# A change to a kernel

A Trainium2 kernel in raw Bass. Each change is traced through the code before it is run; then its result is given, and at the end why.

## The inputs

From the reference program:

~~~python
D_MODEL = 1024
BATCH = 1
SEQ = 512
DEPTH = 1
N_META = 16
D_MIX = D_MODEL
D_SC = D_MIX // 2
D_CF = D_MIX - D_SC
N_GROUPS_SC = 8
N_GROUPS_CF = 8
SC_WIDTH = 3
CF_WIDTH = 31
D_IN = 3 * D_SC + 2 * D_CF
PEER_HEADS = 8
PEER_N_KEYS = 128
PEER_N_EXPERTS = PEER_N_KEYS * PEER_N_KEYS
PEER_D_KEY = 256
PEER_D_HALF = PEER_D_KEY // 2
PEER_TOPK = 16
PEER_CHUNK = 256
EPS = 1e-6
FFN_HIDDEN = 2816
FFN_RESIDUAL_WEIGHT = 0.5
MLA_HEADS = 8
MLA_NOPE_DIM = 64
MLA_ROPE_DIM = 32
MLA_V_DIM = 64
Q_LORA_RANK = 192
KV_LORA_RANK = 128
ROPE_THETA = 10000.0
MAX_POS_OFFSET = 1024
FOX_HEADS = 8
FOX_HEAD_DIM = 64
FOX_WIDTH = FOX_HEADS * FOX_HEAD_DIM
FOX_BF_MIN = 1.0
FOX_BF_MAX = 6.0
MLA_WIDTH = MLA_HEADS * MLA_V_DIM
Q_BLOCK = 128
RMS_EPS = 1e-6
IN_SPLIT_SIZES = (Q_LORA_RANK, KV_LORA_RANK, MLA_ROPE_DIM,
                  FOX_WIDTH, FOX_WIDTH, FOX_WIDTH, FOX_HEADS,
                  D_MODEL, D_MODEL)
IN_WIDTH = sum(IN_SPLIT_SIZES)
_drawn_inputs = setup_inputs
def setup_inputs(seed=0):
    out = dict(first_inputs(seed))
    for name, value in second_inputs(seed + 1).items():
        if name != "x":
            out[name + "_2"] = value
    return out
def setup_inputs(seed=0):
    import zlib
    import numpy as np
    out = dict(_drawn_inputs(seed))
    spreads = {}
    factors = {'cf_ln_b': 2.936,
     'out_norm_g_sc': 3.05,
     'out_norm_g_cf': 2.974,
     'norm_ffn_g': 2.762,
     'ffn1_norm_2': 6.613,
     'mix_norm_2': 8.0,
     'mla_q_lat_norm_2': 8.0,
     'mla_kv_lat_norm_2': 8.0,
     'mla_q_nope_gain_2': 8.0,
     'mla_q_rope_gain_2': 8.0,
     'mla_k_nope_gain_2': 8.0,
     'mla_k_rope_gain_2': 8.0,
     'fox_q_gain_2': 8.0,
     'fox_k_gain_2': 8.0,
     'b_gate_2': 38.303,
     'ffn2_norm_2': 19.834}
    for name, (base, spread) in spreads.items():
        noise = np.random.default_rng([zlib.crc32(name.encode()), seed]).standard_normal(out[name].shape)
        drawn = base * np.exp(spread * noise) if base else spread * noise
        out[name] = __import__('jax').numpy.asarray(drawn.astype(out[name].dtype))
    for name, factor in factors.items():
        out[name] = (out[name] * factor).astype(out[name].dtype)
    return out
~~~

## The kernel

This version passes the check below. Parts that the changes do not touch are left out, as marked.

~~~python
from contextlib import ExitStack
import numpy as np
import concourse.bass as bass
from concourse import mybir
P = 128
F = mybir.dt.float32
U = mybir.dt.uint32
I32 = mybir.dt.int32
R = mybir.dt.float32r
BF = mybir.dt.bfloat16
ALU = mybir.AluOpType
ACT = mybir.ActivationFunctionType
X = mybir.AxisListType.X
EPS = 1e-6
D = 1024
NT = 4
NEG = -3.0e38
C0 = 0.7978845608028654
MAGIC = 12582912.0
TWO_PI = 6.283185307179586
C1 = 6.28125
C2 = float(np.float32(round((TWO_PI - C1) * 2 ** 22) / 2 ** 22))
C3 = float(np.float32(TWO_PI - C1 - C2))
ROWS = {}
COLS = {}
def lay(table, items):
    at = 0
    for name, n in items:
        table[name] = (at, n)
        at += n
    return at
NROW = lay(ROWS, [("g_ffn", 1024), ("g_fin", 1024), ("qr", 32), ("kr", 32), ("bf", 8), ("inv", 16), ("iota", 16)])
NCOL = lay(COLS, [("g_mix", 8), ("sc", 12), ("cf", 124), ("cf_b", 4), ("ln_g", 4), ("ln_b", 4), ("g_sc", 4),
                  ("g_cf", 4), ("g_f1", 8), ("g_m2", 8), ("g_ql", 2), ("g_kv", 1), ("bg", 16), ("g_f2", 8),
                  ("fq", 1), ("fk", 1), ("mq", 1), ("mk", 1), ("g_fc", 8)])
CHUNKS = {}
NCHUNK = lay(CHUNKS, [("cf", 4), ("sc", 4), ("bg", 2), ("wout", 4), ("wq", 8), ("keys", 1), ("f1", 22), ("d1", 12),
                      ("lat", 2), ("fqkv", 6), ("gate", 8), ("qb", 1), ("kvb", 1), ("br", 4), ("wo", 4),
                      ("f2", 22), ("d2", 12)])
CHUNKS["wr"] = (CHUNKS["wq"][0], 8)
def chain_order(p):
    def ffn(f, d):
        return [((f, i, p), 2048) for i in range(22)] + [((d, i, p), 1024 if i % 6 == 5 else 2048) for i in range(12)]
    return (ffn("f1", "d1") + [(("lat", i, p), 4 * 360) for i in range(2)]
            + [(("fqkv", i, p), 2048) for i in range(6)] + [(("gate", 0, p), 2048)]
# ... lines 46 to 51 stand in the diff
ORDER = ([(k, 2048) for k in [("wq", 2), ("sc", 0), ("sc", 1), ("sc", 2), ("wq", 3), ("sc", 3), ("bg", 0), ("wq", 4),
                              ("bg", 1), ("wq", 5), ("wout", 0), ("wout", 2), ("wq", 6), ("wq", 7), ("wout", 1), ("wout", 3)]]
         + [(("wr", i), 2048) for i in range(8)] + chain_order("A") + chain_order("B"))
SPLIT_LATE = ("f1", "d1", "lat", "fqkv", "gate", "br", "wo", "f2", "d2")
def is_split(key):
    return key[0] in SPLIT_LATE and key[2] == "B"
class Chunk:
    def __init__(self, i, key, n, s):
        self.i, self.key, self.n, self.s, self.slot = i, key, n, s, i % 3
        self.landed = 16 * (i // 3 + 2)
W = {}
SPLITS = []
for _i, (_key, _n) in enumerate(ORDER):
    W[_key] = Chunk(_i, _key, _n, len(SPLITS) if is_split(_key) else None)
    if is_split(_key):
        SPLITS.append(W[_key])
EARLY = 0
NPAIR = 7
PAIRS = 512
HALF = 256
START_ROW = 264
PACE = ((64, 3.95), (25, 3.4), (28, 2.1), (36, 3.05), (22, 2.8), (64, 3.95), (PAIRS, 2.6))
def clock(row):
    at, left = 0.0, row - START_ROW
    if left < 0:
        return 2.6 * left
    for n, us in PACE:
        if left <= n:
            break
        at, left = at + n * us, left - n
    return at + left * us
LAST_ON_PE = PAIRS - 7
ON_PE = [i < HALF + 8 or LAST_ON_PE <= i < PAIRS - 2 for i in range(PAIRS)]
SLOTS = 16
ROUTES = ([[n + 1] for n in range(9)] + [[10, 16], [11, 17], [12, 18], [13, 19], [14, 20], [15, 21], [22],
          [23, 24], [25, 26], [27], [28, 29], [30, 31]] + [[]] * 11)
ROUTE_AT = [0] * 32
# ... lines 89 to 97 left out
PIECES = [(name, c, j) for name, n in (("cf", 4), ("sc", 4), ("bg", 2)) for c in range(n) for j in range(2)]
# ... lines 99 to 103 left out
CALLS = [(0, 1, 2), (1, 1, NT), (2, 1, NT), (0, 2, NT)] + [(h, 1, NT) for h in range(3, 8)]
# ... lines 105 to 108 left out
        self.bank, self.before, self.nth, self.after, self.when = bank, before, nth, after, when
# ... lines 110 to 112 left out
    def add(self, stage, banks, us=0.0, told=True):
# ... lines 114 to 128 left out
def plan_banks():
    p = Plan()
    p.add("norm0", [0, 1] * 5)
    p.add("w0", [4, 5, 6, 7, 2, 3, 4, 5, 6, 7])
# ... lines 133 to 166 left out
    for x in "AB":
        p.at = 6
        def ffn(f):
# ... lines 170 to 173 left out
            else:
                for stage, n in (("up", 1), ("rate", 1), ("up", 21)):
# ... lines 176 to 234 left out
class Count:
    def __init__(self):
        self.n = 0
    def up(self):
        self.n += 1
        return 1
# ... lines 241 to 246 left out
def program(nc, x, meta, wts, uv, rows, cols, pos, ident, tri, mask, out):
    with ExitStack() as ctx:
        def sb(name, shape, dt=F):
            return ctx.enter_context(nc.sbuf_tensor(name, shape, dt))
        def sem(name):
            return ctx.enter_context(nc.semaphore(name))
        B = plan_banks().uses
        bank = [ctx.enter_context(nc.psum_tensor(f"bank{i}", [P, 512], F)) for i in range(8)]
        full = [sem(f"bank{i}_full") for i in range(8)]
        outs = [sem(f"bank{i}_out") for i in range(8)]
        resid = sb("resid", [P, NT, D])
        smalls = sb("smalls", [P, 1100])
        rowt = sb("rowt", [P, NROW])
        colt = sb("colt", [P, NCOL])
        idt = sb("idt", [P, P])
        trit = sb("trit", [P, P])
        onest = sb("onest", [P, P])
        ones1 = sb("ones1", [P, P])
        idb = sb("idb", [P, P], BF)
        maskb = sb("maskb", [P, P], BF)
        maskf = sb("maskf", [P, P])
        postt = sb("postt", [P, NT], I32)
        mh = sb("mh", [P, 8])
        base = -(-nc.sbuf_base // 64) * 64
        NA = (nc.sbuf_usable_end - base) // 4 // 16 * 16
        sb("arena", [P, (nc.sbuf_top - nc.sbuf_base) // 4 - 32])
        RAW = NA - 3 * 2048
        LOW = RAW - 2 * 4096
        def ar(name, off, n, dt=F):
            assert off + n <= NA
            return nc.alloc_sbuf_tensor_at(name, [P, n], dt, offset=base + 4 * off)[:]
        def row(name):
            a, n = ROWS[name]
            return rowt[:, a:a + n]
        def col(name, i, rows_=P):
            a, n = COLS[name]
            return colt[0:rows_, a + i:a + i + 1]
        at = [0]
        def small(n):
            at[0] += n
            assert at[0] <= 1100
            return smalls[:, at[0] - n:at[0]]
        w_in = [sem(f"weights_landed{i}") for i in range(3)]
        w_hi, w_lo, w_used = sem("weights_rounded"), sem("weights_split"), sem("weights_used")
        meta_in, const_in, late_in, keys_in = sem("meta_in"), sem("const_in"), sem("late_in"), sem("keys_in")
# ... lines 292 to 298 stand in the diff
        sq_wide, rt_wide, silu_cf = sem("wide_squared"), sem("wide_root"), sem("cf_silu")
        cen, nrm, y_rs = sem("cf_centred"), sem("y_scaled"), sem("y_rate")
        y_hi = sem("y_gained")
        sc_done = sem("sc_done")
        slots_in = [sem(f"first_landed{i}") for i in range(NPAIR)]
        masks = sem("masks_made")
        ft_hi, ft_lo, h_hi, h_lo = sem("rows_rounded"), sem("rows_split"), sem("hidden_rounded"), sem("hidden_split")
        yt_hi, mt_sum, mt_hi = sem("mixer_rounded"), sem("branches_added"), sem("branches_rounded")
        pairs_in = [sem(f"pair_landed{i}") for i in range(NPAIR)]
        dotted, diagd, v_used = sem("dotted"), sem("diag_made"), sem("v_used")
        routed, topped, expd = sem("routed"), sem("top_found"), sem("gates_exp")
        g_step = sem("gate_sum_inverted")
        gated, curved, weighed = sem("gates_ready"), sem("act_gelu"), sem("weighed")
        x2_done = sem("x2_done")
        fin_sq, fin_ms, fin_rs = sem("final_squared"), sem("final_mean"), sem("final_rate")
        added, silud = sem("row_added"), sem("hidden_silu")
        lf_a, lf_b, lf_c, c_made = sem("forget_sum"), sem("forget_abs"), sem("forget_log"), sem("forget_ready")
        angled, sined = sem("angle"), sem("sine")
        lat_sq, lat_ms, lat_rs, lat_scaled = sem("lat_squared"), sem("lat_mean"), sem("lat_rate"), sem("lat_scaled")
        hn_ms, hn_rs, kr_done = sem("head_mean"), sem("head_rate"), sem("key_rope_made")
        gains = sem("query_gains_scaled")
        ext_q, ext_k = sem("fq_extended"), sem("fk_extended")
        least, mixed = sem("row_least"), sem("mixed")
        qm_done = sem("mla_rows")
        m_add = sem("branch_sum")
        sig_done = sem("gates_sigmoid")
        rates_ok, rate_diag, h_scaled = sem("rates_ready"), sem("rate_diag"), sem("hidden_scaled")
        wbufs = [ar(f"raw{i}", RAW + 2048 * i, 2048) for i in range(3)]
        hbufs = [ar(f"half{i}", LOW + 4096 * i, 4096, R).rearrange("p (s n) -> p s n", s=2) for i in range(2)]
        nss, nqs, nrs = small(25), small(25), small(25)
        hrs = small(4)
        MISC, CHAIN, PAIR = 2048, 3584, RAW - 2048 * NPAIR
        S0, S1 = PAIR - 8192, PAIR - 6144
        pair = [ar(f"pair{i}", PAIR + 2048 * i, 2048) for i in range(NPAIR)]
        wq0, wq1 = ar("wq_first", CHAIN, 2048), ar("wq_second", 0, 2048)
        def by_tap(name, at_, n):
            return ar(name, at_, 4 * n).rearrange("p (c t) -> p c t", c=4)
        XT0 = ar("xt0", S0, 8 * TILE0_TOKENS).rearrange("p (k t) -> p k t", k=8)
        upad0, zpad0 = by_tap("upad0", S0 + 1152, 174), by_tap("zpad0", CHAIN + 10240, 146)
        YT0 = ar("yt0", CHAIN + 11264, 1024).rearrange("p (k t) -> p k t", k=8)
# ... lines 339 to 344 stand in the diff
        YTR = ar("yt_rest", S1, 8 * REST).rearrange("p (k t) -> p k t", k=8)
        upadr, zpadr = by_tap("upad_rest", S1 + 3072, 30 + REST), by_tap("zpad_rest", 0, 2 + REST)
        WIDE = S1 + 3072 + 4 * (30 + REST)
        tmpr = [ar(f"factor{i}", CHAIN + 8704 + REST * i, REST) for i in range(2)]
        wide_ms = [ar(f"wide_ms{i}", a, 512) for i, a in enumerate((WIDE, WIDE + 512, CHAIN + 9472))]
        wide_var = [ar(f"wide_var{i}", a, REST) for i, a in enumerate((WIDE, WIDE + REST, CHAIN + 9472, CHAIN + 9472 + REST))]
        rstdr = ar("rstd_rest", WIDE + 1024, REST)
        assert WIDE + 1024 + REST <= PAIR
        yms, yrs, warm = small(8), small(8), small(1)
        S = ar("scores", S0, 8192).rearrange("p (t g n) -> p t g n", t=4, g=16)
        HN = [ar(f"hn{t}", a, 1024) for t, a in enumerate((CHAIN + 10240, CHAIN + 10240, 0, 1024))]
        HD = [[ar(f"hd{t}{j}", a + 1024 * j, 1024) for j in range(2)] for t, a in enumerate((CHAIN, S0))]
        HT = ar("ht", CHAIN + 4096, 4096).rearrange("p (t k n) -> p t k n", t=4, k=8)
        QS = [ar(f"qs{i}", CHAIN + 8192 + 256 * i, 256) for i in range(2)]
        QT = [ar(f"qt{i}", CHAIN + 8192 + 1024 * i, 1024).rearrange("p (s t) -> p s t", s=2) for i in range(2)]
        kbuf = ar("keys", CHAIN + 2048, 2048)
        kv_ = kbuf.rearrange("p (g n) -> p g n", g=16)
        diag = [ar(f"diag{i}", CHAIN + 11264 + 128 * i, 128) for i in range(8)]
        assert CHAIN + 12288 + 288 <= S0
        misc = [MISC]
        def scratch(name, n, dt=F):
            misc[0] += n
            return ar(name, misc[0] - n, n, dt)
        cand, ohb = scratch("cand", 256), scratch("ohb", 512)
        vals = scratch("vals", 32).rearrange("p (s k) -> p s k", s=2)
        idu = scratch("idu", 32, U).rearrange("p (s k) -> p s k", s=2)
        pu = scratch("pu", 16, U)
        pu2 = scratch("pu2", 32, U).rearrange("p (s n) -> p s n", s=2)
        ef = scratch("ef", 32).rearrange("p (s n) -> p s n", s=2)
        gat = scratch("gat", 16 * SLOTS).rearrange("p (b n) -> p b n", b=SLOTS)
        idx = scratch("idx", 16 * SLOTS, U).rearrange("p (b n) -> p b n", b=SLOTS)
        sm = scratch("sm", 4 * SLOTS).rearrange("p (b n) -> p b n", b=SLOTS)
        assert misc[0] <= CHAIN
        actv, cact, sact, hgate = (small(8) for _ in range(4))
        tact, wgt, minus = small(8), small(8), small(1)
        LAYER = CHAIN + 6144
        assert LAYER + 12544 <= PAIR - 2048 + 2 * 256
        KFT = {x: ar(f"kft{x}", a, 2048).rearrange("p (h t) -> p h t", h=8) for x, a in zip("AB", (CHAIN, PAIR))}
        KMT = {x: ar(f"kmt{x}", a + 2048, 2048).rearrange("p (h t) -> p h t", h=8) for x, a in zip("AB", (CHAIN, PAIR))}
        VV = {x: ar(f"vv{x}", a + 4096, 1024).rearrange("p (t n) -> p t n", t=2) for x, a in zip("AB", (CHAIN, PAIR))}
        VM = {x: ar(f"vm{x}", a + 5120, 1024).rearrange("p (t n) -> p t n", t=2) for x, a in zip("AB", (CHAIN, PAIR))}
# ... lines 386 to 416 left out
        assert MISC + 512 + 1024 <= CHAIN and PAIR + 6144 <= LOW
        FTS = {"1": [FT2[0], ar("ft_early", LAYER + 10752, 8 * HALF, R).rearrange("p (k t) -> p k t", k=8)], "m": FT2, "2": parted("ft_late", CHAIN, CHAIN + 2048, 8)}
# ... lines 419 to 454 left out
        def taken(e, stage, n):
            b = B[stage, n]
            e.wait_ge(outs[b.bank], b.after)
# ... lines 458 to 475 left out
        def loads(e):
# ... lines 477 to 487 left out
            def first(n):
                (name, k), place, slot = FIRST_LOADS[n]
                if name == "wout":
                    filled(e, "w0", n - 6)
# ... lines 492 to 499 left out
            e.dma_start(colt[:], cols).then_inc(const_in, 16)
# ... lines 501 to 507 left out
            for dst, src in ((onest, ident[1]), (ones1, ident[2]), (trit, tri), (maskf, mask), (rowt, rows),
                             (postt, pos)):
                e.dma_start(dst[:], src).then_inc(late_in, 16)
# ... lines 511 to 530 left out
        def products(e):
# ... lines 532 to 561 left out
            def tile0_in(n):
                name = FIRST_LOADS[n][0][0]
                w = first_weights(n).rearrange("p (k n) -> p k n", k=8)
                a, b_ = (16, TILE0_TOKENS) if name == "bg" else (0, TILE0_TOKENS)
                o, done = fresh("w0", n)
                for j in range(2):
                    for kt in range(8):
                        ins = mm(o[:, j * (b_ - a):(j + 1) * (b_ - a)], w[:, kt, j * P:(j + 1) * P], XT0[:, kt, a:b_],
# ... lines 570 to 575 left out
            def rest_in(n, part):
                name, c, j = PIECES[n]
                if name == "cf":
# ... lines 579 to 654 left out
            e.wait_ge(taps_done, 4)
            colsum("mean", 0, [YT0[:, 4 + ct, :] for ct in range(4)], P)
# ... lines 657 to 660 left out
            y_out("ysc", 0, first_weights(10).rearrange("p (k n) -> p k n", k=4), lambda k: YT0[:, k, :], 0)
            e.wait_ge(sq_wide, 2)
            mean_squares("ms", 0, [wide0[1]])
            y_out("ysc", 1, first_weights(11).rearrange("p (k n) -> p k n", k=4), lambda k: YT0[:, k, :], 0)
# ... lines 665 to 667 left out
            y_out("ycf", 0, first_weights(12).rearrange("p (k n) -> p k n", k=4), lambda k: YT0[:, k, :], 4)
            y_out("ycf", 1, first_weights(13).rearrange("p (k n) -> p k n", k=4), lambda k: YT0[:, k, :], 4)
# ... lines 670 to 707 left out
            def later():
                yield MEAN
                e.wait_ge(taps_done, 8)
# ... lines 711 to 730 left out
            def call(c):
                h, a, b_ = CALLS[c]
                n = (b_ - a) * P
                yield CALL_ROW[c]
                for t in range(a, b_):
# ... lines 736 to 738 left out
                for s in range(2):
                    o, done = fresh("q3", 2 * c + s)
                    for kt in range(8):
                        if kt % 4 == 0:
                            yield CALL_ROW[c] + (4 * s + kt // 2 if n > P else 0)
                        ins = mm(o[:, 0:n].rearrange("p (t n) -> p t n", n=P), w[:, kt, s * P:(s + 1) * P], HT[:, a:b_, kt, :],
# ... lines 745 to 747 left out
                for s in range(2):
                    taken(e, "q3", 2 * c + s)
                    o, done = fresh("S3", 2 * c + s)
                    for t in range(b_ - a):
# ... lines 752 to 859 left out
            def rates_out(k):
                o, done = fresh("rate" + k + "B", 0)
# ... lines 862 to 1045 left out
        def vector(e):
            vs_ = Count()
            def mine():
                e.wait_ge(v_step, vs_.n)
            def tt(o, a, b, op):
                return e.tensor_tensor(o, a, b, op)
            def ts(o, a, s1, s2, op0, op1=None):
                return e.tensor_scalar(o, a, s1, None, op0) if op1 is None else e.tensor_scalar(o, a, s1, s2, op0, op1)
            def stt(o, a, s, b, op0, op1):
                return e.scalar_tensor_tensor(out=o, in0=a, scalar=s, in1=b, op0=op0, op1=op1)
            def mean_of(k, i, n=P):
                c = NORMS[k] + i
                e.wait_ge(n_sq, c + 1)
                ts(nqs[0:n, c:c + 1], nss[0:n, c:c + 1], 1.0 / D, EPS, ALU.mult, ALU.add).then_inc(n_ms, 1)
            def split(s, steps=(0, 1)):
                if s is not None:
                    c = SPLITS[s]
                    for m in steps:
                        cut = slice(m * c.n // 2, (m + 1) * c.n // 2)
                        e.wait_ge(w_hi, 2 * s + m + 1)
                        tt(half(s)[:, 1, cut], wbufs[c.slot][:, cut], half(s)[:, 0, cut].bitcast(F),
                           ALU.subtract).then_inc(w_lo, 1)
            def tile_in(i, n, off):
                ga = COLS["g_mix"][0]
                for q in range(2):
                    o, out_ = filled(e, "norm0", 2 * i + q)
                    pv = o[:].rearrange("p (j n) -> p j n", j=4)[:, :, 0:n]
                    gv = colt[:, ga + 4 * q:ga + 4 * q + 4].unsqueeze(2).to_broadcast([P, 4, n])
                    tt(XT0[:, 4 * q:4 * q + 4, off:off + n], pv, gv, ALU.mult).then_inc(out_, 1)
            def conv(dst, src, wname, k, ct, base_, n, nth, after_):
                w0, last = COLS[wname][0] + ct * k, 0
                for j in range(1, k):
                    if j == 1:
                        e.wait_ge(first_tap, nth)
                    else:
                        e.wait_ge(v_step, last)
                    ins = stt(dst, src[:, ct, base_ + j:base_ + j + n], colt[:, w0 + j:w0 + j + 1], dst, ALU.mult, ALU.add)
                    if j == k - 1:
                        ins.then_inc(after_, 1)
                    else:
# ... lines 1086 to 1091 stand in the diff
                return tt(dst, o[:, a:b_], tmp0[(nth - 1) % 2], ALU.mult).then_inc(out_, 1)
            e.memset(mh[:], -0.5).then_inc(padded, 1)
            e.memset(upad0[:, :, 0:30], 0.0).then_inc(padded, 1)
            e.memset(zpad0[:, :, 0:2], 0.0).then_inc(padded, 1)
            e.memset(minus, -1.0).then_inc(padded, 1)
            e.memset(warm, 1.0).then_inc(padded, 1)
            e.wait_ge(const_in, 32)
            tt(id2, idt[:, 0:64], idt[:, 64:128], ALU.add).then_inc(masks, 1)
            mean_of(0, 0, 16)
            mean_of(0, 1)
# ... lines 1102 to 1108 stand in the diff
                    for g in (a, b_):
                        if g is not None and n and next(taps0[g], 0) is None:
                            n -= 1
                    if n == before:
                        return
            factored("w0", 0, upad0[:, 0, 30:30 + T], 1, 0, T)
            weave(10, 0)
            factored("w0", 1, upad0[:, 1, 30:30 + T], 2, 0, T)
            weave(14, 0, 1)
            factored("w0", 2, upad0[:, 2, 30:30 + T], 3, 0, T)
            weave(16, 0, 1)
            factored("w0", 3, upad0[:, 3, 30:30 + T], 4, 0, T)
            weave(16, 1, 2)
            mean_of(0, 2)
            factored("w0", 4, zpad0[:, 0, 2:2 + T], 5, T, 2 * T)
            weave(8, 1, 2)
            mean_of(0, 3)
            weave(8, 1, 2)
            factored("w0", 5, zpad0[:, 1, 2:2 + T], 6, T, 2 * T)
            weave(8, 2, 3)
            mean_of(0, 4)
            taken(e, "w0", 3)
            e.tensor_copy(upadr[:, :, 0:30], upad0[:, :, 144:174]).then_inc(heads_kept, 1)
            weave(8, 2, 3)
            factored("w0", 6, zpad0[:, 2, 2:2 + T], 7, T, 2 * T)
            weave(16, 2, 3)
# ... lines 1135 to 1140 stand in the diff
            convs = [conv(YT0[:, ct, :], zpad0, "sc", 3, ct, 16, P, 5 + ct, sc_done) for ct in range(4)]
            for _ in range(2):
                for g in convs:
                    next(g)
            def centred(i, dst, n):
                o, out_ = filled(e, "mean", i)
                tt(dst, dst, o[:, 0:n].unsqueeze(1).to_broadcast([P, 4, n]), ALU.subtract).then_inc(out_, 1)
            def gated_y(stage, n, cols_, dst, nth, inc=True):
                o, out_ = filled(e, stage, n)
                e.wait_ge(sc_done, nth)
                ins = tt(dst, dst, o[:, cols_], ALU.mult)
                if inc:
                    ins.then_inc(out_, 1)
            centred(0, YT0[:, 4:8, :], P)
            for ct in range(4):
                gated_y("w0", 8 + ct // 2, slice(ct % 2 * P, ct % 2 * P + P), YT0[:, ct, :], ct + 1, ct % 2)
            def y_mean(stage, n, a, b_):
                o, out_ = filled(e, stage, n)
                ts(yms[:, a:b_], o[:, 0:b_ - a], 1.0, EPS, ALU.mult, ALU.add).then_inc(out_, 1)
            def add_tile(stage, n, t, h, scale=None, after=None):
                o, out_ = filled(e, stage, n)
                r = resid[:, t, h * 512:(h + 1) * 512]
                if after is not None:
                    taken(e, stage, after)
                if scale is None:
                    tt(r, o[:], r, ALU.add).then_inc(out_, 1)
                else:
                    stt(r, o[:], scale, r, ALU.mult, ALU.add).then_inc(out_, 1)
            def variance(i, dst, n):
                o, out_ = filled(e, "var", i)
                ts(dst, o[:, 0:n], 1.0, EPS, ALU.mult, ALU.add).then_inc(out_, 1)
            def spread(i, dst, rate_, n):
                e.wait_ge(rt_wide, i + 1)
                e.reciprocal(rate_, rate_).then_inc(v_step, vs_.up())
                mine()
                tt(dst, dst, rate_.unsqueeze(1).to_broadcast([P, 4, n]), ALU.mult).then_inc(nrm, 1)
            taps = [conv(YTR[:, 4 + ct, :], upadr, "cf", 31, ct, 0, REST, 9 + ct, taps_done) for ct in range(4)]
# ... lines 1178 to 1192 left out
            spread(0, YT0[:, 4:8, :], rstd0, P)
# ... lines 1194 to 1202 left out
            def normed_in(k, gname):
                stage = "norm" + k if k[0] != "m" else "norm_" + k
                ga = COLS[gname][0]
# ... lines 1206 to 1208 left out
                for n in range(4):
# ... lines 1210 to 1212 left out
                    gv = colt[:, ga + 4 * q:ga + 4 * q + 4].unsqueeze(2).to_broadcast([P, 4, P])
                    tt(FT[:, 4 * q:4 * q + 4, i * P:(i + 1) * P], four(o[:]), gv, ALU.mult).then_inc(out_, 1)
            def turned_gained(k, i, gname, tmps, qs=(0, 1)):
                stage, ga = "norm" + k if k[0] != "m" else "norm_" + k, COLS[gname][0]
                for q in qs:
                    n = 2 * i + q
                    o, out_ = filled(e, stage, n)
                    gv = colt[:, ga + 4 * q:ga + 4 * q + 4].unsqueeze(2).to_broadcast([P, 4, P])
# ... lines 1221 to 1258 left out
            def second_ffn(f):
# ... lines 1260 to 1264 left out
                taken(e, f"rate{f}B", 0)
# ... lines 1266 to 1287 left out
            def turned_angle(shift):
                ts(KI, ANG, 1.0 / TWO_PI, shift, ALU.mult, ALU.add).then_inc(v_step, vs_.up())
                mine()
                ts(KI, KI, MAGIC, None, ALU.add).then_inc(v_step, vs_.up())
                mine()
                ts(KI, KI, MAGIC, None, ALU.subtract).then_inc(v_step, vs_.up())
                mine()
                stt(RR, KI, -C1, ANG, ALU.mult, ALU.add).then_inc(v_step, vs_.up())
                mine()
                stt(RR, KI, -C2, RR, ALU.mult, ALU.add).then_inc(v_step, vs_.up())
                mine()
                stt(RR, KI, -C3, RR, ALU.mult, ALU.add).then_inc(v_step, vs_.up())
                mine()
                if shift:
                    ts(RR, RR, TWO_PI / 4, None, ALU.add).then_inc(v_step, vs_.up())
                    mine()
                ts(RR, RR, 3.1415925, -3.1415925, ALU.min, ALU.max).then_inc(angled, 1)
            def positions(c):
                if c == 4:
                    e.tensor_copy(PF, postt[:]).then_inc(v_step, vs_.up())
                    mine()
                    tt(ANG, PF.unsqueeze(2).to_broadcast([P, 4, 16]), row("inv").unsqueeze(1).to_broadcast([P, 4, 16]),
                       ALU.mult).then_inc(v_step, vs_.up())
                    mine()
# ... lines 1312 to 1315 left out
                if c == 12:
                    e.wait_ge(sined, 2)
                    for dst, src, q in ((ANG, COS, 0), (SG1, SIN, 0), (RR, COS, 1), (KI, SIN, 1)):
                        g = row("qr")[:, 16 * q:16 * q + 16].unsqueeze(1).to_broadcast([P, 4, 16])
                        tt(dst, src, g, ALU.mult).then_inc(v_step, vs_.up())
# ... lines 1321 to 1325 left out
            def head_means(parts, tmp, src):
                tt(tmp, src, src, ALU.mult).then_inc(v_step, vs_.up())
                mine()
                for a, b_ in parts:
                    ss, _, _ = place(heads[0] + parts.index((a, b_)))
                    e.tensor_reduce(ss, tmp[:, :, a:b_], X, ALU.add).then_inc(v_step, vs_.up())
                mine()
                for a, b_ in parts:
                    ss, q, _ = place(heads[0])
                    heads[0] += 1
                    ts(q, ss, 1.0 / (b_ - a), EPS, ALU.mult, ALU.add).then_inc(hn_ms, 1)
            def head_scaled(dst, n):
# ... lines 1338 to 1340 left out
                return tt(dst, dst, r.unsqueeze(2).to_broadcast([P, 8, n]), ALU.mult)
# ... lines 1342 to 1346 left out
            def extend(which, p, signal):
                c, o, v_ = (64, 65, -1.0) if which == "fq" else (65, 64, 1.0)
                mine()
# ... lines 1350 to 1353 left out
            def rope(dst, src, k, tables, tmp):
                c1, s1, c2, s2 = (x.unsqueeze(1).to_broadcast([P, k, 16]) for x in tables)
                a, b_, c_, d_ = (tmp[:, i * k * 16:(i + 1) * k * 16].rearrange("p (h n) -> p h n", h=k)
                                 for i in range(4))
                x1, x2 = src[:, :, 0:16], src[:, :, 16:32]
                mine()
                tt(a, x1, c1, ALU.mult).then_inc(v_step, vs_.up())
                tt(b_, x2, s2, ALU.mult).then_inc(v_step, vs_.up())
                tt(c_, x2, c2, ALU.mult).then_inc(v_step, vs_.up())
                tt(d_, x1, s1, ALU.mult).then_inc(v_step, vs_.up())
                mine()
                tt(dst[:, :, 0:16], a, b_, ALU.subtract).then_inc(v_step, vs_.up())
                return tt(dst[:, :, 16:32], c_, d_, ALU.add)
            def prepared(p, n):
# ... lines 1368 to 1377 left out
                if n in (4 + later, 15 + later):
                    mine()
# ... lines 1380 to 1388 left out
            def gate_scaled(c):
# ... lines 1390 to 1392 left out
                for piece in SIGS["B"]:
                    n = piece.shape[1] // HALF
                    if 0 <= first - at < n:
                        dst = piece[:, (first - at) * HALF:(first - at + 2) * HALF]
                    at += n
                tt(dst.rearrange("p (j t) -> p j t", j=2), o[:].rearrange("p (j t) -> p j t", j=2),
                   RATE["m"].unsqueeze(1).to_broadcast([P, 2, HALF]), ALU.mult).then_inc(out_, 1)
            def attention(p):
                t0, nth = T0[p], NTH[p]
                for n in range(38):
# ... lines 1403 to 1429 left out
                    if 0 <= r < 32 and r % 8 == 7:
# ... lines 1431 to 1433 left out
                        mine()
# ... lines 1435 to 1440 left out
            def chain(p):
# ... lines 1442 to 1477 left out
                mine()
# ... lines 1479 to 1484 left out
                for i in range(2):
# ... lines 1486 to 1490 left out
                    stt(KR[:, t, :], LAT[:, i, 320:352], qr_[:, 8 + t:9 + t], row("kr"), ALU.mult,
# ... lines 1492 to 1564 left out
                if p == "A":
                    ga, gb = COLS["g_fc"][0], COLS["g_f1"][0]
                    tt(colt[:, ga:ga + 8], colt[:, ga:ga + 8], colt[:, gb:gb + 8], ALU.mult).then_inc(v_step, vs_.up())
# ... lines 1568 to 1570 left out
                    mine()
# ... lines 1572 to 1574 left out
            def scaled_row(c, t, dst, gname):
                return stt(dst, resid[:, t, :], nrs[:, c:c + 1], row(gname), ALU.mult, ALU.mult)
# ... lines 1577 to 1594 left out
            def rest():
# ... lines 1596 to 1598 left out
                for ct, due in enumerate((24, 32, 36, 42)):
# ... lines 1600 to 1602 left out
                    for _ in conv(YTR[:, ct, :], zpadr, "sc", 3, ct, 0, REST, 13 + ct, sc_done):
# ... lines 1604 to 1635 left out
            def top16(dst, di, src, after=None):
                e.max(dst[:, 0:8], src).then_inc(v_step, vs_.up())
                yield
                mine()
                e.max_index(di[:, 0:8], dst[:, 0:8], src).then_inc(v_step, vs_.up())
                yield
                mine()
                e.match_replace(src, dst[:, 0:8], src, NEG).then_inc(v_step, vs_.up())
                yield
                mine()
                e.max(dst[:, 8:16], src).then_inc(v_step, vs_.up())
                yield
                mine()
                ins = e.max_index(di[:, 8:16], dst[:, 8:16], src)
# ... lines 1650 to 1658 left out
            def route(n):
# ... lines 1660 to 1666 left out
                for s in range(2):
                    mine()
                    yield from top16(vals[:, s, :], idu[:, s, :], S[:, t_, 2 * h + s, :])
                mine()
# ... lines 1671 to 1673 left out
                mine()
# ... lines 1675 to 1682 left out
                mine()
# ... lines 1684 to 1687 left out
                mine()
                tt(oh, oh, idu.unsqueeze(2).to_broadcast([P, 2, 16, 16]), ALU.mult).then_inc(v_step, vs_.up())
                yield
                mine()
                e.tensor_reduce(ef, oh, X, ALU.add).then_inc(v_step, vs_.up())
                yield
                mine()
                if n < SLOTS:
                    if n >= 2:
                        taken(e, "perm", 2 * n - 4)
                    stt(ixf[n % 2], ef[:, 0, :], 128.0, ef[:, 1, :], ALU.mult, ALU.add).then_inc(routed, 1)
                else:
                    stt(idx[:, r, :], ef[:, 0, :], 128.0, ef[:, 1, :], ALU.mult, ALU.add).then_inc(routed, 1)
# ... lines 1701 to 1713 left out
            def add_row(i):
# ... lines 1715 to 1718 left out
                stt(r, pair[i % NPAIR][:, 1024:2048], wgt[:, i % 8:i % 8 + 1], r, ALU.mult, ALU.add).then_inc(added, 1)
# ... lines 1720 to 1790 left out
            mine()
# ... lines 1792 to 1794 left out
        def scalar(e):
            ss = Count()
# ... lines 1797 to 1831 left out
            def factor(n):
                o, _ = filled(e, "w0", n)
                if n >= 2:
                    taken(e, "w0", n - 2)
                a, f = (TILE0_TOKENS, ACT.Sigmoid) if n < 4 else (0, ACT.Copy)
                act(tmp0[n % 2], o[:, a:a + TILE0_TOKENS], f).then_inc(tmp_made, 1)
            def tap(dst, src, wname, k, ct, bias, base_, n):
                w0 = COLS[wname][0] + ct * k
                w, s = colt[:, w0:w0 + 1], src[:, ct, base_:base_ + n]
                if bias is None:
                    act(dst, s, ACT.Copy, scale=w).then_inc(first_tap, 1)
                else:
                    act(dst, s, ACT.Identity, scale=w, bias=bias).then_inc(first_tap, 1)
            def cf_tap(ct):
                taken(e, "w0", ct)
                tap(YT0[:, 4 + ct, :], upad0, "cf", 31, ct, col("cf_b", ct), 16, P)
            def sc_tap(ct):
                taken(e, "w0", 4 + ct)
                tap(YT0[:, ct, :], zpad0, "sc", 3, ct, None, 16, P)
# ... lines 1851 to 1869 left out
            act(warm, warm, ACT.Sqrt).then_inc(s_step, ss.up())
            def gained(dst, gname, ct):
                act(dst, dst, ACT.Copy, scale=col(gname, ct)).then_inc(y_hi, 1)
# ... lines 1873 to 1875 left out
            act(wide0[0].rearrange("p (c n) -> p c n", c=4), YT0[:, 4:8, :], ACT.Square).then_inc(sq_wide, 1)
            for n in (8, 9):
                taken(e, "w0", n)
            act(wide0[1].rearrange("p (c n) -> p c n", c=4), YT0[:, 0:4, :], ACT.Square).then_inc(sq_wide, 1)
            e.wait_ge(sq_wide, 2)
            for ct in range(4):
                gained(YT0[:, ct, :], "g_sc", ct)
            taken(e, "var", 0)
            act(rstd0, rstd0, ACT.Sqrt).then_inc(rt_wide, 1)
            e.wait_ge(s_step, ss.n)
            act(warm, warm, ACT.Silu).then_inc(s_step, ss.up())
            e.wait_ge(nrm, 1)
            for ct in range(4):
                act(YT0[:, 4 + ct, :], YT0[:, 4 + ct, :], ACT.Silu, scale=col("ln_g", ct), bias=col("ln_b", ct)).then_inc(silu_cf, 1)
            filled(e, "ms", 0)
            e.wait_ge(silu_cf, 4)
            act(wide0[1].rearrange("p (c n) -> p c n", c=4), YT0[:, 4:8, :], ACT.Square).then_inc(sq_wide, 1)
            e.wait_ge(sq_wide, 3)
            for ct in range(4):
                gained(YT0[:, 4 + ct, :], "g_cf", ct)
# ... lines 1896 to 1900 left out
            def rest_tap(ct):
                taken(e, "R", 2 * ct)
                e.wait_ge(heads_kept, 1)
                tap(YTR[:, 4 + ct, :], upadr, "cf", 31, ct, col("cf_b", ct), 0, REST)
# ... lines 1905 to 1937 left out
            def rates_in(k):
                o, out_ = filled(e, "rate" + k + "B", 0)
# ... lines 1940 to 1980 left out
            def heads_out(stage, n0, n, dst, i, gain):
                for q in range(2):
                    o, out_ = filled(e, stage, n0 + q)
                    act(dst[0:n, 4 * q:4 * q + 4, i * P:(i + 1) * P], o[0:n, :].rearrange("p (j t) -> p j t", j=4),
                        ACT.Copy, scale=col(gain, 0, n)).then_inc(out_, 1)
            def prepared(p, n):
# ... lines 1987 to 1993 left out
                if n in (4, 15):
                    i = n // 15
                    e.wait_ge(kr_done, 2 * (NTH[p] + 1))
                    for h in range(2):
# ... lines 1998 to 2000 left out
                        act(d[:, :, 64:96], KR2[:, T0[p] + i, :].unsqueeze(1).to_broadcast([P, 4, 32]),
                            ACT.Copy).then_inc(s_step, ss.up())
                        act(VM[p][:, i, h * 256:(h + 1) * 256].rearrange("p (h n) -> p h n", h=4), src[:, :, 64:128],
                            ACT.Copy).then_inc(s_step, ss.up())
# ... lines 2005 to 2009 left out
            def gate_in(p, c):
                o, out_ = filled(e, "gate" + p, c)
                act(SIG[p][2 * c], o[:, 0:HALF], ACT.Identity, bias=col("bg", 2 * c)).then_inc(s_step, ss.up())
                act(SIG[p][2 * c + 1], o[:, HALF:2 * HALF], ACT.Identity, bias=col("bg", 2 * c + 1)).then_inc(out_, 1)
            def second_sigmoids(a, b_):
                e.wait_ge(s_step, ss.n)
                for x in range(a, b_):
# ... lines 2017 to 2061 left out
            def chain(p):
# ... lines 2063 to 2095 left out
                def forgets():
# ... lines 2097 to 2099 left out
                    act(LB[:, two], LA[:, two], ACT.Exp, scale=-1.0).then_inc(s_step, ss.up())
                    e.wait_ge(s_step, ss.n)
# ... lines 2102 to 2104 left out
                for i in range(2):
# ... lines 2106 to 2109 left out
                    act(TMP[:, 0:192], LAT[:, i, 0:192], ACT.Square, accum_out=qs[:, t:t + 1]).then_inc(s_step, ss.up())
                    act(TMP[:, 192:320], LAT[:, i, 192:320], ACT.Square,
                        accum_out=qs[:, 4 + t:5 + t]).then_inc(s_step, ss.up())
# ... lines 2113 to 2136 left out
                for i in range(2):
# ... lines 2138 to 2140 left out
                    act(QLT[:, 0, sl], o[:, 0:P], ACT.Copy, scale=col("g_ql", 0)).then_inc(s_step, ss.up())
                    act(QLT[0:64, 1, sl], o[0:64, P:2 * P], ACT.Copy, scale=col("g_ql", 1, 64)).then_inc(s_step, ss.up())
# ... lines 2143 to 2147 left out
                e.wait_ge(s_step, ss.n)
# ... lines 2149 to 2202 left out
            def call(c):
                h, a, b_ = CALLS[c]
                n = (b_ - a) * P
# ... lines 2206 to 2209 left out
                for s in range(2):
                    yield CALL_ROW[c] + (9 + s if n > P else 3)
                    o, out_ = filled(e, "S3", 2 * c + s)
                    act(S[:, a:b_, 2 * h + s, :], o[:, 0:n].rearrange("p (t n) -> p t n", t=b_ - a), ACT.Copy).then_inc(out_, 1)
# ... lines 2214 to 2286 left out
            def gates(n):
                r = n % SLOTS
                e.wait_ge(topped, RANK[n] + 1)
                act(sm[:, r, 0:1], gat[:, r, 0:1], ACT.Copy, scale=-1.0).then_inc(s_step, ss.up())
                e.wait_ge(s_step, ss.n)
# ... lines 2292 to 2316 left out
            gates(0)
            first, strands = Paced(chain("A")), (Paced(heads()), Paced(rest()), Paced(calls()))
            for n in range(32):
                for k in range(16):
                    i, j = 16 * n + k, (16 * n + k) % 8
                    weigh(i)
                    if ON_PE[i]:
                        if i >= 8:
                            row_used(e, i - 8)
                        e.wait_ge(weighed, i + 1)
                        if i < HALF:
                            act(diag[j][:, 0:64], id2, ACT.Copy, scale=wgt[:, j:j + 1]).then_inc(diagd, 1)
                        else:
                            act((diag if i < LAST_ON_PE else late_diag)[j], idt[:], ACT.Copy, scale=wgt[:, j:j + 1]).then_inc(diagd, 1)
                    for r, row_ in TOP_ROW.items():
                        if row_ == i:
                            gates(r)
                    if k == (7 if n == 8 else 2) and n and n % 8 == 0:
                        final_row(n // 8 - 1)
                    for strand in strands:
                        strand.until(i)
                    first.until(clock(i))
                    if i == PAIRS - 3:
                        row_used(e, PAIRS - 5)
                        rounded(EARLY)
            first.until(1e9)
            final_row(NT - 1)
            turned_first("1B", 1, nearly)
            rounded(EARLY + 1)
            e.wait_ge(x2_done, NT)
            squared("1B", 1, resid[:, 3, :], frow[1])
            rates_spread("1B")
            for _ in chain("B"):
                pass
        def pool(e):
            def rate(k, i, n=P):
                c = NORMS[k] + i
# ... lines 2354 to 2361 stand in the diff
            y_rate("ms", 0, 0, 1)
            y_rate("mc", 0, 4, 5)
            def rates(k):
                for i in range(2):
                    yield when("norm" + k if k[0] != "m" else "norm_" + k, 0) - 16.0
                    rate(k, i)
            def chain(p):
                t0, nth = T0[p], NTH[p]
                def head_rate(j):
                    e.wait_ge(hn_ms, j + 1)
                    e.tensor_tensor(sm8[(3 * j + 2) % 12], sm8[(3 * j + 1) % 12], mh[:], ALU.pow).then_inc(hn_rs, 1)
                if p == "A":
                    yield from rates("1" + p)
                else:
                    rate("1B", 1)
                yield from rates("m" + p)
                for j, k in enumerate((t0, 4 + t0, 8 + t0)):
                    yield when("fq" + p, 0)
                    e.wait_ge(lat_ms, 3 * nth + j + 1)
                    e.tensor_tensor(qr_[:, k:k + 2], qi_[:, k:k + 2], mh[:, 0:2], ALU.pow).then_inc(lat_rs, 1)
                for j, (which, i) in enumerate((("fq", 0), ("fq", 1), ("fk", 0), ("fk", 1))):
                    yield when(which + p, i) + 3.0
                    head_rate(10 * nth + j)
                for j, n in enumerate((2, 2, 5, 13, 13, 16)):
                    yield when("look" + p, n)
                    head_rate(10 * nth + 4 + j)
                yield from rates("2" + p)
                if p == "A":
                    yield clock(505)
                    rate("1B", 0)
            rate("hn", 0)
            def final_rate(t):
                c = FINAL + t
                e.wait_ge(fin_ms, t + 1)
                e.tensor_tensor(nrs[:, c:c + 1], nqs[:, c:c + 1], mh[:, 0:1], ALU.pow).then_inc(fin_rs, 1)
            def gates(n):
# ... lines 2398 to 2402 left out
            def rest():
                yield 70
                y_rate("ms", 1, 1, 4)
                for stage, t, due in (("m", 1, 97), ("m", 2, 101), ("s", 1, 102), ("m", 3, 105), ("s", 2, 106), ("s", 3, 110)):
# ... lines 2407 to 2409 left out
                    else:
                        rate("hn", t)
# ... lines 2412 to 2414 left out
            for i in range(PAIRS):
# ... lines 2416 to 2428 left out
                elif i < 6:
                    filled(e, "w0", 4 + i)
# ... lines 2431 to 2460 left out
def arrange(i):
# ... lines 2462 to 2464 left out
    def put(name, k, block):
        kt = -(-block.shape[0] // P)
        dst = w[CHUNKS[name][0] + k]
        for j in range(kt):
            b = block[j * P:(j + 1) * P]
            dst[0:b.shape[0], j * b.shape[1]:(j + 1) * b.shape[1]] = b
    wi = a["w_in"][0]
    for c in range(4):
        s = slice(c * P, (c + 1) * P)
        put("cf", c, np.concatenate([wi[:, 1536:2048][:, s], wi[:, 2048:2560][:, s]], 1))
# ... lines 2475 to 2511 left out
    def putc(name, v):
        at, m = COLS[name]
# ... lines 2514 to 2519 left out
    for name, v in (("sc", a["sc_conv_w"][0]), ("cf", a["cf_conv_w"][0])):
# ... lines 2521 to 2523 left out
    at = COLS["g_ql"][0]
    cols[:, at] = ql[0:P]
    cols[0:64, at + 1] = ql[P:192]
    for name, k in (("fq", "fox_q_gain_2"), ("fk", "fox_k_gain_2"), ("mq", "mla_q_nope_gain_2"), ("mk", "mla_k_nope_gain_2")):
        cols[:, COLS[name][0]] = 1.0
        cols[0:64, COLS[name][0]] = a[k][0]
# ... lines 2530 to 2551 left out
~~~

## The check

Each version is built for the chip and then run in the instruction-level simulator with its race detector on. The run must end, and the outputs must be finite and agree with the reference within bounds. A version can fail by a data race, a semaphore race, a deadlock, NaN or inf, wrong values, a read of memory that it has not written, or a refusal by the build. The simulator fills memory that was never written with NaN and refuses most reads of bytes that still belong to an earlier tile. The race detector takes semaphore waits and drains, with what follows from them, as order. Queue order serves between TensorE's matmuls and transposes, except in the row-tile case below; on another engine it does not order a compute instruction's write after an earlier compute instruction's read, whatever the distance. It also counts as data races, when nothing orders them, two engines on one PSUM bank and 32-partition quadrant, reads included; two matmuls from different row tiles of one tiling mode into one bank and quadrant; and two Pool instructions in which different Q7 cores both read or both write the same 16 partitions, the cores being counted from each operand's start partition. A wait on an engine's compute instruction covers its earlier compute instructions. Most reads of SBUF or PSUM bytes last written under another tensor's name are refused, padding included.

## Change 1, to the kernel above

~~~diff
--- before.py
+++ after.py
@@ -46,6 +46,7 @@
             + [(("qb", 0, p), 1536), (("kvb", 0, p), 1024)] + [(("gate", i, p), 2048) for i in range(1, 8)] + [(("br", i, p), 2048) for i in range(4)]
             + [(("wo", i, p), 2048) for i in range(4)] + ffn("f2", "d2"))
 TILE0_TOKENS, REST = 144, 384
+SHARED = 11
 FIRST_LOADS = ([(("cf", 0), "pair", 6)] + [(("cf", 1 + i), "raw", i) for i in range(3)] + [(("sc", i), "pair", i) for i in range(4)]
                + [(("bg", i), "pair", 4 + i) for i in range(2)]
                + [(("wout", k), "pair", i) for i, k in enumerate((0, 2, 1, 3))])
@@ -292,7 +293,7 @@
         wq0_in, wq1_in = sem("first_head_landed"), sem("second_head_landed")
         x_in = [sem(f"x{i}_in") for i in range(NT)]
         stored = sem("stored")
-        v_step, s_step = sem("vector_step"), sem("scalar_step")
+        v_step, s_step, p_step, p_taps = sem("vector_step"), sem("scalar_step"), sem("pool_tap"), sem("pool_taps_summed")
         n_sq, n_ms, n_rs, n_row = sem("norm_squared"), sem("norm_mean"), sem("norm_rate"), sem("norm_row")
         padded, first_tap, taps_done = sem("padded"), sem("first_tap"), sem("conv_done")
         tmp_made, heads_kept = sem("factor_made"), sem("conv_heads_kept")
@@ -339,6 +340,7 @@
         tmp0 = [ar(f"factor0{i}", CHAIN + 12288 + 144 * i, 144) for i in range(2)]
         wide0 = [ar(f"wide0{i}", a, 512) for i, a in enumerate((CHAIN + 8192, CHAIN + 9472))]
         rstd0 = ar("rstd0", CHAIN + 9984, 128)
+        pool_sum, pool_term = (ar(f"pool_taps{i}", CHAIN + 4096 + P * i, P) for i in range(2))
         h0, sqb0 = ar("h0", S1, 1024), ar("sq0", S1 + 3072, 1024)
         hs = [ar(f"hs{i}", S1 + 1024 + 1024 * i, 1024) for i in range(2)]
         XTR = ar("xt_rest", CHAIN + 5120, 8 * REST).rearrange("p (k t) -> p k t", k=8)
@@ -1086,6 +1088,16 @@
                         ins.then_inc(v_step, vs_.up())
                         last = vs_.n
                     yield
+            def shared_conv():
+                dst, w0, last = YT0[:, 5, :], COLS["cf"][0] + 31, 0
+                for j in range(1, SHARED):
+                    if j == 1:
+                        e.wait_ge(first_tap, 2)
+                    else:
+                        e.wait_ge(v_step, last)
+                    stt(dst, upad0[:, 1, 16 + j:16 + j + P], colt[:, w0 + j:w0 + j + 1], dst, ALU.mult, ALU.add).then_inc(v_step, vs_.up())
+                    last = vs_.n
+                    yield
             def factored(stage, n, dst, nth, a, b_):
                 o, out_ = filled(e, stage, n)
                 e.wait_ge(tmp_made, nth)
@@ -1102,7 +1114,7 @@
             tile_in(0, 16, 0)
             tile_in(1, P, 16)
             T = TILE0_TOKENS
-            taps0 = [conv(YT0[:, 4 + ct, :], upad0, "cf", 31, ct, 16, P, ct + 1, taps_done) for ct in range(4)]
+            taps0 = [conv(YT0[:, 4 + ct, :], upad0, "cf", 31, ct, 16, P, ct + 1, taps_done) if ct != 1 else shared_conv() for ct in range(4)]
             def weave(n, a, b_=None):
                 while n:
                     before = n
@@ -1135,6 +1147,9 @@
             factored("w0", 7, zpad0[:, 3, 2:2 + T], 8, T, 2 * T)
             weave(99, 2, 3)
             weave(99, 0, 1)
+            e.wait_ge(p_taps, 1)
+            mine()
+            tt(YT0[:, 5, :], YT0[:, 5, :], pool_sum, ALU.add).then_inc(taps_done, 1)
             taken(e, "w0", 7)
             e.tensor_copy(zkept, zpad0[:, :, 144:146]).then_inc(v_step, vs_.up())
             zkept_at = vs_.n
@@ -2354,8 +2369,28 @@
                 e.wait_ge(n_ms, c + 1)
                 e.tensor_tensor(nrs[0:n, c:c + 1], nqs[0:n, c:c + 1], mh[0:n, 0:1], ALU.pow).then_inc(n_rs, 1)
             e.wait_ge(padded, 1)
-            for i in range(5):
+            p_made = Count()
+            def shared_taps(a, b_):
+                w0 = COLS["cf"][0] + 31
+                for j in range(a, b_):
+                    dst = pool_sum if j == SHARED else pool_term
+                    if j > SHARED + 1:
+                        e.wait_ge(p_step, p_made.n)
+                    e.tensor_scalar(dst, upad0[:, 1, 16 + j:16 + j + P], colt[:, w0 + j:w0 + j + 1], 1.0, ALU.mult, ALU.mult).then_inc(p_step, p_made.up())
+                    if j > SHARED:
+                        e.wait_ge(p_step, p_made.n)
+                        ins = e.tensor_tensor(pool_sum, pool_sum, pool_term, ALU.add)
+                        if j == 30:
+                            ins.then_inc(p_taps, 1)
+                        else:
+                            ins.then_inc(p_step, p_made.up())
+            for i in range(2):
                 rate(0, i, P if i else 16)
+            taken(e, "w0", 1)
+            shared_taps(SHARED, 18)
+            for i, (a, b_) in zip((2, 3, 4), ((18, 22), (22, 26), (26, 31))):
+                rate(0, i)
+                shared_taps(a, b_)
             def y_rate(stage, n, a, b_):
                 taken(e, stage, n)
                 e.tensor_tensor(yrs[:, a:b_], yms[:, a:b_], mh[:, a:b_], ALU.pow).then_inc(y_rs, 1)
~~~

### Trace

1. The hunks in order.
 - H1: constant `SHARED = 11`.
 - H2: two semaphores, `p_step` and `p_taps`.
 - H3: `pool_sum` at CHAIN+4096..4224 and `pool_term` at CHAIN+4224..4352, each [128, 128] fp32.
 - H4: VectorE generator `shared_conv`, taps 1..10 of cf channel tile 1 into `YT0[:, 5, :]`.
 - H5: `taps0[1]` becomes `shared_conv()`, so the `weave` calls advance differently.
 - H6: VectorE waits `p_taps`, adds `pool_sum` to `YT0[:, 5, :]` and increments `taps_done`.
 - H7: Pool computes taps 11..30 among the five `rate(0, i)` calls, after `taken(e, "w0", 1)`.

2. H1/H2. `SHARED` has three uses: `range(1, SHARED)` in H4, the dst and wait tests, and `shared_taps(SHARED, 18)`. The two semaphores are unpacked from a matching tuple of four. `p_step` is incremented and waited only by Pool. `p_taps` has one increment, at j == 30, and one wait of 1.

3. H3, space. Which printed buffers hold CHAIN+4096..4352?
 - `wq0` ends at CHAIN+2048, and `kbuf` covers CHAIN+2048..4096.
 - `XTR` starts at CHAIN+5120, `wide0` at CHAIN+8192, `zpad0` at CHAIN+10240.
 - `HT` covers CHAIN+4096..8192, so its t=0 block of 1024 words lies over the new buffers. `VV["A"]`, at CHAIN+4096, belongs to the second layer.

 Lines 386 to 416 are left out, so aliases there cannot be checked. `HT` tile 0 holds the normalised rows after the mixer output for token tile 0. That output needs `YT0[:, 4:8]`, which needs `taps_done` 4, which comes from the add that reads `pool_sum`. An `HT` write is therefore ordered behind that read through PE and the bank semaphores, not by queue order alone. Pool's own accesses end before `p_taps`. The later `HT` write covers the block under its own name.

4. H3, first reads. At j=11, `dst = pool_sum if j == SHARED` writes all 128 columns. At j=12, `pool_term` is written before the first `tensor_tensor` reads both. No unwritten byte is read.

5. H4, indices. `w0 = COLS["cf"][0] + 31` equals `COLS["cf"][0] + ct * k` for ct=1, k=31. The source slice `upad0[:, 1, 16 + j:16 + j + P]` is the one `conv` uses with base 16. ScalarE's `cf_tap(1)` does tap 0 plus bias, VectorE does 1..10, and Pool does 11..30. That makes 31 taps, each once. The largest slice, j=30, ends at 16+30+128 = 174, the width of `upad0`. Only the summation order changes, in fp32.

6. H4, waits. j=1 waits `first_tap` 2, as the old `conv` with nth=2 did. j=2..10 wait `v_step` at the value set by this generator's preceding tap. Other generators may advance `vs_.n` meanwhile, but `last` stays that instruction's value, and a wait on it covers the earlier taps. The read-modify-write chain on `YT0[:, 5]` is ordered.

7. H5, weave by hand. A normal `conv` yields 30 times, `shared_conv` 10. Write g0..g3 for the four.
 - `weave(10, 0)`: g0=10.
 - `weave(14, 0, 1)`: g0=17, g1=7.
 - `weave(16, 0, 1)`: three pairs give g0=20, g1=10. g1 then returns 0, and the ten left give g0=30.
 - `weave(16, 1, 2)`: g2=16.
 - Two `weave(8, 1, 2)`: g2=24, then 30; the second stops with n=2 unchanged and returns.
 - Two `weave(8, 2, 3)`: g3=16.
 - `weave(16, 2, 3)`: g3=30, then returns.
 - Both `weave(99, ...)` calls return without progress.

 Could an earlier `first_tap` wait now block? g2 still starts in `weave(16, 1, 2)` after `factored` 3, and g3 still starts after `factored` 5. In the old schedule g2 and g3 also had their first step in those same calls. No new dependency on ScalarE's order arises.

8. H6. `p_taps` 1 covers Pool's sum. `mine()` waits `v_step` at `vs_.n`, which includes g1's tenth tap, so both inputs of the add are complete. `taps_done` gets three increments from g0, g2 and g3 and the fourth here, all from VectorE. PE's `e.wait_ge(taps_done, 4)` therefore covers all four channel tiles, and the later `e.wait_ge(taps_done, 8)` keeps its count. Both operands start at partition 0, so the different-quadrant hang that the Trainium skill's VectorE page describes does not apply.

9. H7, what Pool reads. `taken(e, "w0", 1)` waits on the bank of w0 use 1, bank 5 in `[4, 5, 6, 7, ...]`. The increment is on VectorE's `factored("w0", 1, upad0[:, 1, 30:30 + T], ...)`, which writes columns 30..173. The memset of columns 0..29 is earlier on VectorE and is covered by that wait. `colt` arrives under `const_in`, and VectorE waited `const_in` 32 before that instruction, so the order reaches Pool too. ScalarE's `cf_tap(1)` rests on the same `taken`. Pool never touches PSUM here.

10. H7, the `p_step` count.
 - j=11: scalar op makes 1.
 - j=12: the test `j > SHARED + 1` is false. The scalar op makes 2, Pool waits 2 (covering the write at 1), and the add makes 3.
 - j=13: waits 3, scalar op makes 4, waits 4, add makes 5.
 - Middle, j=18 in the second call: `p_made` persists. j=17's add made 13; Pool waits 13, makes 14, waits 14, makes 15.
 - Last, j=30: j=29's add made 37; Pool waits 37, makes 38, waits 38, and the add raises `p_taps`.

 The only unwaited pair is j=11 and j=12, which write different buffers and read one source. Do different Q7 cores meet on partitions? Every operand starts at partition 0, `rate(0, 0, 16)` included, so core k has the same 16 partitions throughout. The Trainium skill's GPSIMD page warns that consecutive Pool instructions are no barrier between cores when partitions cross; none cross, and every dependent pair also waits.

11. H7, operands. `tensor_scalar` takes an SBUF fp32 stream, a [P, 1] fp32 pointer and the immediate 1.0, with mult twice. `tensor_tensor` add is fp32 in SBUF, beside the `pow` already run there. The Trainium skill does not list `tensor_scalar` with a pointer scalar on Pool; nothing printed forbids it. A small doubt remains.

12. Deadlock. Pool now waits for w0 use 1 before `rate(0, 2)`. Does w0 use 1 need `rate(0, 2)`? VectorE does `factored` 1 before `mean_of(0, 2)`, and `rate(0, 2)` already waited for that mean. Rates 3 and 4 add only Pool's own `p_step` waits. VectorE waits `p_taps` after `mean_of(0, 4)`, so all of Pool's inputs come earlier on VectorE. `y_rate("ms", 0, 0, 1)` follows the taps, and its mean follows the add. No cycle.

13. Reuse of `upad0` under Pool's reads. It lies at S0+1152..1848, later covered by `HD[1]` and `S`. Any old overwriter had to wait for g3, which ended in `weave(99, 2, 3)` in the old schedule (19 taps before it). The `p_taps` wait now stands right after that place on VectorE, so events after the old end of g3 also follow Pool's last read. The copy to `upadr` only reads `upad0`.

14. Weighing. No race, missing write, miscount or cycle was found. The riskiest new access is Pool's write and VectorE's read of `pool_sum` over `HT` tile 0. It is closed by `e.wait_ge(p_taps, 1)` and by `taps_done` 4, on which every `HT` value depends. What remains is an unseen alias in the left-out lines and the legality of the Pool operand form. The forecast is a pass.

Verdict before the run: it passes the check (chance of passing: 88 in 100).

### Result

The version passed the check.

## Why change 1 passed

A near version deadlocked:

~~~text
DeadlockException: Deadlock detected!
simulate(): machine quiescent with 18 timeline(s) still parked — deadlock:
  core 0 I-15132: parked on SemWait { wait: SyncWait { sync_type: semaphore, id: 115, ant_name: Some("bank7_out"), wait_mode: sem_ge_imm, wait_value: Some(1), wait_reg: None }, receive_overhead_ns: 8 }
  core 0 I-21969: parked on SemWait { wait: SyncWait { sync_type: semaphore, id: 138, ant_name: Some("norm_mean"), wait_mode: sem_ge_imm, wait_value: Some(3), wait_reg: None }, receive_overhead_ns: 35 }
[cut]
~~~

From that version to this one:

~~~diff
--- before.py
+++ after.py
@@ -1099,8 +1099,4 @@
                     last = vs_.n
                     yield
-                e.wait_ge(p_taps, 1)
-                e.wait_ge(v_step, last)
-                tt(dst, dst, pool_sum, ALU.add).then_inc(taps_done, 1)
-                yield
             def factored(stage, n, dst, nth, a, b_):
                 o, out_ = filled(e, stage, n)
@@ -1152,4 +1148,7 @@
             weave(99, 2, 3)
             weave(99, 0, 1)
+            e.wait_ge(p_taps, 1)
+            mine()
+            tt(YT0[:, 5, :], YT0[:, 5, :], pool_sum, ALU.add).then_inc(taps_done, 1)
             taken(e, "w0", 7)
             e.tensor_copy(zkept, zpad0[:, :, 144:146]).then_inc(v_step, vs_.up())
~~~

The riskiest place is VectorE's wait for Pool's taps. Pool raises `p_taps` only at tap 30, after `rate(0, 2)`, `rate(0, 3)` and `rate(0, 4)`, whose `n_ms` waits need 3, 4 and 5. VectorE supplies those in `mean_of(0, 2)` to `mean_of(0, 4)`. Here `e.wait_ge(p_taps, 1)` follows `weave(99, 0, 1)`, after all three means.

The near version had the wait inside `shared_conv`, as its eleventh step. Hand count: after `weave(14, 0, 1)` strand 0 stands at 17 and strand 1 at 7. Three rounds of `weave(16, 0, 1)` bring them to 20 and 10, and the next round asks strand 1 for its eleventh step. VectorE then parks on `p_taps`, before `factored("w0", 3, ...)` and before `mean_of(0, 2)`.

The message fits. The `norm_mean` wait for 3 is likely Pool's `rate(0, 2)`. The `bank7_out` wait for 1 is likely a wait for the release of w0 use 3, such as `taken(e, "w0", 3)`; that use lies in bank 7 and is released by `factored` 3. VectorE's own park is not in the printed part. The deciding rule is that VectorE runs its stream in order, so it cannot reach an increment behind a wait that needs it.

The `p_taps` wait and `mine()` also order the add after both partial sums.

The trace in hindsight. The forecast was right. Step 12 decided it: the means come before `p_taps` on VectorE, so Pool can finish; the near run shows the cycle when that order is reversed. The recount of step 7 (10; 17 and 7; 20 and 10; then 30) and of step 10 (13 after j=17, 37 after j=29, 38 at j=30) agrees with the code. Steps 3 and 13 rested partly on left-out lines about aliases and later overwriters. Step 11's doubt about Pool's `tensor_scalar` with a pointer scalar is settled for this build and simulator only; a run on a chip is not run.

To carry over. When part of a chain moves to another engine and its result is awaited inside interleaved generators, count the generator steps to find where the wait falls in the stream. Then check that every increment the other engine needs first is issued before that point.
